# A change to a kernel

A Trainium2 kernel in raw Bass. Each change is traced through the code before it is run; then its result is given, and at the end why.

## The inputs

From the reference program:

~~~python
D_MODEL = 2048
BATCH = 1
SEQ = 256
DEPTH = 1
GLA_HEADS = 4
GLA_DK = 128
GLA_DV = 256
GLA_RANK = 16
GLA_GATE_TEMP = 16.0
GLA_CHUNK = 64
GLA_K = GLA_HEADS * GLA_DK
GLA_V = GLA_HEADS * GLA_DV
MOBA_HEADS = 8
MOBA_HD = 128
MOBA_W = MOBA_HEADS * MOBA_HD
MOBA_BLOCK = 256
MOBA_TOPK = 3
MOBA_QCHUNK = 32
IN_SIZES = (GLA_K, GLA_K, GLA_V, GLA_V, GLA_RANK, MOBA_W, MOBA_W, MOBA_W, D_MODEL, D_MODEL)
IN_WIDTH = sum(IN_SIZES)
FFN_DIM = 5632
CONV_WIDTH = 3
N_MOD = 6
EPS = 1e-6
kernel_name = "hybrid_gla_moba_convffn_block"
_drawn_inputs = setup_inputs
def setup_inputs(seed: int = 0) -> dict:
    key = jax.random.key(seed)
    ks = jax.random.split(key, 20)
    D, L = D_MODEL, DEPTH
    def w(k, shape, fan_in, s=1.0):
        return jax.random.normal(k, shape, jnp.float32) * (s * fan_in ** -0.5)
    def gain(k, shape):
        return 1.0 + 0.05 * jax.random.normal(k, shape, jnp.float32)
    return {
        "x": jax.random.normal(ks[0], (BATCH, SEQ, D), jnp.float32),
        "c": jax.random.normal(ks[1], (BATCH, D), jnp.float32),
        "w_ada": w(ks[2], (L, D, N_MOD * D), D, 0.5),
        "b_ada": 0.02 * jax.random.normal(ks[3], (L, N_MOD * D), jnp.float32),
        "g_pre_mix": gain(ks[4], (L, D)),
        "w_in": w(ks[5], (L, D, IN_WIDTH), D),
        "w_alpha_up": w(ks[6], (L, GLA_RANK, GLA_K), GLA_RANK),
        "b_alpha": 0.1 * jax.random.normal(ks[7], (L, GLA_K), jnp.float32),
        "g_gla_head": gain(ks[8], (L, GLA_DV)),
        "w_gla_out": w(ks[9], (L, GLA_V, D), GLA_V),
        "w_moba_out": w(ks[10], (L, MOBA_W, D), MOBA_W),
        "w_o": w(ks[11], (L, D, D), D),
        "g_post_mix": gain(ks[12], (L, D)),
        "g_pre_ffn": gain(ks[13], (L, D)),
        "w_up": w(ks[14], (L, D, 2 * FFN_DIM), D),
        "w_conv": w(ks[15], (L, CONV_WIDTH, 2 * FFN_DIM), CONV_WIDTH),
        "b_conv": 0.02 * jax.random.normal(ks[16], (L, 2 * FFN_DIM), jnp.float32),
        "w_down": w(ks[17], (L, FFN_DIM, D), FFN_DIM),
        "g_post_ffn": gain(ks[18], (L, D)),
    }
def setup_inputs(seed=0):
    import zlib
    import numpy as np
    out = dict(_drawn_inputs(seed))
    spreads = {}
    factors = {'b_alpha': 4.361,
     'g_gla_head': 4.412,
     'g_post_mix': 3.842,
     'g_pre_ffn': 2.85,
     'b_conv': 7.648,
     'g_post_ffn': 4.078}
    for name, (base, spread) in spreads.items():
        noise = np.random.default_rng([zlib.crc32(name.encode()), seed]).standard_normal(out[name].shape)
        drawn = base * np.exp(spread * noise) if base else spread * noise
        out[name] = __import__('jax').numpy.asarray(drawn.astype(out[name].dtype))
    for name, factor in factors.items():
        out[name] = (out[name] * factor).astype(out[name].dtype)
    return out
~~~

## The kernel

This version passes the check below. Parts that the changes do not touch are left out, as marked.

~~~python
import concourse.bass as bass
from concourse import mybir
from contextlib import ExitStack
F32 = mybir.dt.float32
F32R = mybir.dt.float32r
U8 = mybir.dt.uint8
ALU = mybir.AluOpType
ACT = mybir.ActivationFunctionType
AX = mybir.AxisListType
ds = bass.ds
P = 128
KB = 1024
def layer_kernel(nc, x, c, w_ada, b_ada, g_pre_mix, w_in, w_alpha_up, b_alpha, g_gla_head, w_gla_out,
# ... lines 14 to 16 left out
    KT = D // P
# ... lines 18 to 70 left out
    M_SH1, M_SC1, M_GT1, M_SH2, M_SC2, M_GT2 = range(6)
# ... lines 72 to 85 left out
    with ctx:
# ... lines 87 to 104 left out
        ident = at("ident", 98.25, [P])
        ones = at("ones", 98.75, [P])
        mods = at("mods", 99.25, [6, KT])
# ... lines 108 to 111 left out
        modsf = mods[:, :, :].rearrange("p m k -> p (m k)")
# ... lines 113 to 133 left out
        acc0 = at("acc0", 148, [2, 2, 512])
# ... lines 135 to 149 left out
        C = at("C", 171.5, [P])
        ssb = at("ssb", 172, [2, 3 * P])
        pT = at("pT", 175, [2, 3 * P])
        qk = at("qk", 178, [2, TOK])
        grt = at("grt", 180, [2, TOK])
        tg = at("tg", 182, [2, TOK])
        mqk = at("mqk", 184, [2, 2, TOK])
        vmv = at("vmv", 188, [TT, 512])
        ada3 = at("ada3", 196, [1, 1024])
        tmp = at("tmp", 192, [2, 2, TOK])
        acc_b = at("acc_b", 200.5, [1024])
        causal = at("causal", 204.5, [2 * TOK])
        mask8 = at("mask8", 206.5, [8, P], U8)
        side8 = at("side8", 207.5, [2, P], U8)
        mT = at("mT", 160, [KT, 2 * TOK], F32R)
        G1 = at("G1", 192, [D])
        aT = at("aT", 160, [FT, TOK])
        ps = ctx.enter_context(nc.psum_tensor("ps", [P, 8, 512], F32))
        COL_PRE1, COL_PRE2, COL_GH, COL_CONV = 96, 128, 160, 162
        COL_CB = COL_CONV + 3 * 2 * FT
        def sems(names):
            return [sem(n) for n in names.split()]
        c_in, x_in, rows_in, gate_in, xr_in, bias_in, g1_in, g2_in = sems("c_in x_in rows_in gate_in xr_in bias_in g1_in g2_in")
        arr = sems("arr0 arr1 arr2 arr3")
        unit_in = sems("unit_in0 unit_in1 unit_in2 unit_in3 unit_in4 unit_in5 unit_in6 unit_in7")
        ada_in = sems("ada_in0 ada_in1 ada_in2 ada_in3 ada_in4")
        hi_done, lo_done, used = sems("hi_done lo_done used")
        half_in, half_hi, half_lo = sems("half_in half_hi half_lo")
        pool_step, dve_step, act_step, conv_step = sems("pool_step dve_step act_step conv_step")
# ... lines 179 to 184 stand in the diff
        h2_act, h2_dve, h2_hi, h2_ready = sems("h2_act h2_dve h2_hi h2_ready")
        gate_copy, gate_add = sems("gate_copy gate_add")
        low_x, low_ready, z_done, z_abs, z_ln, la_ready, tri_done, bT_ready = sems(
            "low_x low_ready z_done z_abs z_ln la_ready tri_done bT_ready")
        cross, evac, vm_evac = sems("cross evac vm_evac")
        e_ready, exp_done, level_ready, gram_done, select_done, a01_done, a_done = sems(
            "e_ready exp_done level_ready gram_done select_done a01_done a_done")
        av_done, sq_done, root_done, rr_ready, ot_done, ott_done, tanh_done, og_f = sems(
            "av_done sq_done root_done rr_ready ot_done ott_done tanh_done og_f")
        qk_done, nb_ready, p_ready, pn_ready, pt_done, ptc_done, pv_done, om_f = sems(
            "qk_done nb_ready p_ready pn_ready pt_done ptc_done pv_done om_f")
        oo_hi, oo_ready, sig_done, gated_y, m_done, mt_done, mt_hi, mt_ready = sems(
            "oo_hi oo_ready sig_done gated_y m_done mt_done mt_hi mt_ready")
        g_done, g_ready, g_hi, g_lo, g_copied = sems("g_done g_ready g_hi g_lo g_copied")
        x_sq, z_sq, cross_sum, half_sum = sems("x_sq z_sq cross_sum half_sum")
        y_done, ysq, ysum, ysqrt, y_read, x2_ready, x2_sum, diag_ready = sems(
            "y_done ysq ysum ysqrt y_read x2_ready x2_sum diag_ready")
        cross5, up_ready, cb_done, conv_g, gelu_done, conv_done = sems("cross5 up_ready cb_done conv_g gelu_done conv_done")
        a_hi, a_ready, out_ready, out_done = sems("a_hi a_ready out_ready out_done")
        block = ctx.enter_context(nc.Block())
        def unit_buffer(u):
            return (ada, ada2, ada3)[unit_slot(u) // 2][:, unit_slot(u) % 2, :]
        def fills(w):
            return 32 * (w // 4 + 1)
        def group_pair(I, g):
            return (5 * I + g + 1) % 2
        def og_tile(t):
            return t if t < 4 else t + 4
        def om_tile(t):
# ... lines 214 to 236 left out
        def _(sp):
# ... lines 238 to 241 left out
            def load_grid(w, src, k0, kn, col, n):
                for j in range(2):
                    a, b = kn * j // 2, kn * (j + 1) // 2
                    fill(w, grid(w, n)[:, a:b, :], src[:, k0 + a:k0 + b, col:col + n])
            def load_head(I, n):
                w = W_HEAD + HEAD_N * I + n
                if n < 2:
                    dst = raw[:, w % 4, :].rearrange("p (k two n) -> p k two n", two=2, n=P)
                    for j, col in enumerate((C_GQ, C_GK)):
                        fill(w, dst[:, :, j, :], win[:, 8 * n:8 * n + 8, I * P + col:I * P + col + P])
                elif 6 <= n <= 9:
                    for j, col in enumerate((C_GV, C_MV)):
                        fill(w, grid(w, 512)[:, :, 256 * j:256 * (j + 1)], win[:, 4 * (n - 6):4 * (n - 5), I * 256 + col:I * 256 + col + 256])
# ... lines 255 to 268 left out
            for w in range(W_HEAD):
# ... lines 270 to 281 left out
                for _k in range(2):
# ... lines 283 to 323 left out
        def _(pool):
# ... lines 325 to 329 left out
            made(pool.memset(ones[:, :], 1.0))
            made(pool.memset(eps[:, :], EPS))
            made(pool.memset(ident[:, :], 0.0))
            made(pool.affine_select(out=ident[:, :], in_=ident[:, :], compare_op=ALU.not_equal, fill=1.0, base=0,
# ... lines 334 to 353 left out
            def bias_row(part, acc):
                pool.wait_ge(acc_zero, part - 3)
                pool.dma_start(acc[0:1, :], b_ada[:, PART_COL[part]:PART_COL[part] + 1024]).then_inc(bias_in, 16)
            pool.wait_ge(mod_done, 4)
# ... lines 358 to 360 left out
            for u in range(8 * KT):
                part, t = divmod(u, KT)
# ... lines 363 to 382 left out
                pool.dma_start(unit_buffer(u), wada[:, t, PART_COL[part]:PART_COL[part] + 1024]).then_inc(ada_in[unit_slot(u)], 16)
        @block.scalar
        def _(act):
            steps = [0]
            def link(ins):
                steps[0] += 1
                ins.then_inc(act_step, 1)
                act.wait_ge(act_step, steps[0])
# ... lines 391 to 394 left out
            act.dma_start(xn[:, :, :], x_v).then_inc(x_in, 16)
            act.wait_ge(c_in, 16)
            act.activation(scol[:, :], ccol[:, :], ACT.Silu).then_inc(scol_ready, 1)
            act.dma_start(rows[0:96, 0, :], b_ada[0].rearrange("(r p) -> r p", p=P)).then_inc(rows_in, 16)
            for j, g in enumerate((g_pre_mix, g_post_mix, g_pre_ffn, g_post_ffn)):
                act.dma_start(rows[KT * j:KT * (j + 1), 1, :], g[0].rearrange("(r p) -> r p", p=P)).then_inc(rows_in, 16)
            act.dma_start(rows[64:66, 1, :], g_gla_head[0].rearrange("(r p) -> r p", p=P)).then_inc(rows_in, 16)
            for j in range(3):
                act.dma_start(rows[0:2 * FT, 2 + j, :], w_conv[0, j].rearrange("(r p) -> r p", p=P)).then_inc(rows_in, 16)
            act.dma_start(rows[0:2 * FT, 5, :], b_conv[0].rearrange("(r p) -> r p", p=P)).then_inc(rows_in, 16)
            act.dma_start(walpha[0:RANK, :], w_alpha_up[0]).then_inc(gate_in, 16)
            act.dma_start(walpha[RANK:RANK + 1, :], b_alpha).then_inc(gate_in, 16)
            act.wait_ge(x_in, 16)
            act.wait_ge(pool_step, 2)
            for tt in range(TT):
                act.activation(junk[:, :], xn[:, tt, :], ACT.Square, accum_out=stat[:, tt:tt + 1]).then_inc(xsq, 1)
                act.wait_ge(xsq, tt + 1)
            act.activation(stat[:, 2:4], stat[:, 0:2], ACT.Sqrt, scale=1.0 / D, bias=eps[:, :]).then_inc(xsqrt, 1)
            act.wait_ge(colsT, 1)
            act.activation(cols[:, 0:426], ps[:, 0, 0:426], ACT.Copy).then_inc(cols_read, 1)
            act.activation(cols[:, 426:NCOL], ps[:, 1, 0:NCOL - 426], ACT.Copy).then_inc(cols_read, 1)
            act.wait_ge(cols_read, 1)
            act.activation(cols[:, COL_GH:COL_GH + 2], cols[:, COL_GH:COL_GH + 2], ACT.Copy, scale=0.5).then_inc(cols_read, 1)
            act.wait_ge(dve_step, 1)
            for tt in range(TT):
                act.activation(xn[:, tt, :], xn[:, tt, :], ACT.Copy, scale=stat[:, 2 + tt:3 + tt]).then_inc(xn_ready, 1)
            for b in range(8):
                act.wait_ge(xt_done, b + 1)
                two = ps[:, (b + 2) % 8, :].rearrange("p (k t) -> p k t", k=2)
# ... lines 424 to 429 stand in the diff
                    k = 4 * q + j
                    ins = act.activation(h32[:, j, :], xT[:, k, TOK:], ACT.Identity,
                                         bias=mods[:, M_SH1, k:k + 1], scale=mods[:, M_SC1, k:k + 1])
                ins.then_inc(h_act, 1)
                act.wait_ge(h_act, q)
                act.activation(hT[:, 4 * q:4 * q + 2, 0:TOK], h32[:, 0:2, :], ACT.Copy).then_inc(h_hi, 1)
                act.wait_ge(h_dve, q)
                act.activation(hT[:, 4 * q + 2:4 * q + 4, 0:TOK], h32[:, 2:4, :], ACT.Copy).then_inc(h_hi, 1)
            act.wait_ge(half_in, 16)
            act.activation(hi[:, 0, 0:1024], raw[:, 0, 0:1024], ACT.Copy).then_inc(half_hi, 1)
            act.wait_ge(arr[0], fills(0))
            act.activation(hi[:, 0, 1024:], raw[:, 0, 1024:], ACT.Copy).then_inc(hi_done, 1)
            act.wait_ge(mods_ready, 1)
            for k in (2, 3):
                ins = act.activation(h32[:, k, :], xT[:, k, TOK:], ACT.Identity, bias=mods[:, M_SH1, k:k + 1], scale=mods[:, M_SC1, k:k + 1])
            link(ins)
            act.activation(hT[:, 2:4, 0:TOK], h32[:, 2:4, :], ACT.Copy).then_inc(first_hi, 1)
            for w in (1, 2):
                split_hi(w)
            def gate_out(w):
                q, s = gate_at(w)
                if w != W_LOW and gate_copied(q, s):
                    cb, pair = GATE_CB[q][s], GATE_PAIR[q][s]
                    act.wait_ge(used, w + 1)
                    act.activation(GA[:, cb // 4, :, 512 * (cb % 4):512 * (cb % 4 + 1)], ps[:, 2 * pair:2 * pair + 2, :],
                                   ACT.Copy).then_inc(gate_copy, 1)
            for w in range(W_HEAD):
                if 0 < w < W_LOW:
                    gate_out(w - 1)
# ... lines 459 to 465 left out
                if w == W_LOW + 2:
# ... lines 467 to 469 left out
                    link(act.activation(zabs[:, :, :], zabs[:, :, :], ACT.Exp, scale=-1.0))
# ... lines 471 to 491 left out
            for I in range(HEADS):
                for n in range(HEAD_N):
# ... lines 494 to 525 left out
                    if n in (6, 8):
                        act.wait_ge(mod_done, 4 + I + 1)
                        for j in range(2 * n - 12, 2 * n - 8):
                            part = ps[:, 6 + j // 4, P * (j % 4):P * (j % 4 + 1)]
                            col = M_SH2 * KT + 8 * I + j
                            act.activation(part, part, ACT.Identity, accum_out=modsf[:, col:col + 1]).then_inc(part_read, 1)
# ... lines 532 to 534 left out
                    if n == 9:
                        act.wait_ge(nb_ready, I + 1)
                        for hd in range(2):
                            for qt in range(TT):
                                v = ssb[:, hd, score_cols(qt)]
                                j = 2 * hd + qt
                                act.activation(v, v, ACT.Exp, scale=SCALE, bias=stat[:, 20 + j:21 + j],
                                               accum_out=stat[:, 24 + j:25 + j]).then_inc(p_ready, 1)
                    if n == 11:
                        act.wait_ge(av_done, I + 1)
                        for t in range(TT):
                            act.activation(ot[:, t, :], ps[:, 4, DV * t:DV * (t + 1)], ACT.Square,
                                           accum_out=stat[:, 12 + t:13 + t]).then_inc(sq_done, 1)
# ... lines 548 to 584 left out
            def y_square(branch, tt, b):
                act.wait_ge(*y_bank_done(branch, tt, b))
                act.activation((junk3 if branch else junk2)[:, b, :], ps[:, 4 * tt + b, :], ACT.Square,
                               accum_out=stat[:, 32 + 4 * tt + b:33 + 4 * tt + b]).then_inc(ysq, 1)
# ... lines 589 to 605 left out
            def h2_scale(b, js):
                k0, tt, bank, slot = h2_place(b)
# ... lines 608 to 610 left out
                for j in js:
                    ins = act.activation(h32b[:, slot, j, :], ps[:, bank, P * j:P * (j + 1)], ACT.Identity,
                                         bias=mods[:, M_SH2, k0 + j:k0 + j + 1], scale=mods[:, M_SC2, k0 + j:k0 + j + 1])
                if js[-1] == 3:
                    ins.then_inc(h2_act, 1)
            def h2_round(b):
                k0, tt, bank, slot = h2_place(b)
# ... lines 618 to 622 left out
            def gated_square(b):
                act.wait_ge(y_read, 5 + b)
                act.activation(junk3[:, b, :], yt[:, 1, 512 * b:512 * (b + 1)], ACT.Square, scale=float(D) ** -0.5,
                               accum_out=stat[:, 40 + b:41 + b]).then_inc(z_sq, 1)
            act.activation(stat[:, 8:9], eps[:, :], ACT.Sqrt)
            act.wait_ge(xr_in, 16)
            act.activation(junk5[:, 0:1536], x2[:, 1, 0:1536], ACT.Square, scale=float(D) ** -0.5, accum_out=stat[:, 47:48]).then_inc(x_sq, 1)
# ... lines 630 to 635 left out
            for j in range(2):
                cs = slice(1024 * j, 1024 * (j + 1))
                act.wait_ge(x2_ready, 1 + j)
                act.activation(yt[:, 0, cs], x2[:, 0, cs], ACT.Square, accum_out=stat[:, 9 + j:10 + j]).then_inc(xsq, 1)
# ... lines 640 to 648 left out
            act.activation(yt[:, 1, 1536:], x2[:, 1, 1536:], ACT.Square, accum_out=stat[:, 43:44]).then_inc(xsq, 1)
# ... lines 650 to 666 left out
            def up_tasks(i, g, slots):
# ... lines 668 to 672 left out
                for ct in range(2):
                    f = 2 * i + FT * g + ct
                    act.activation(cv[:, ct, :], up[:, ct, 2:], ACT.Identity, scale=cols[:, ds(f + COL_CONV + 4 * FT, 1)],
# ... lines 676 to 720 left out
        def _(dve):
            steps = [0]
            def link(ins, wait=True):
                ins.then_inc(dve_step, 1)
                steps[0] += 1
                if wait:
                    linked()
                return steps[0]
# ... lines 729 to 738 left out
            def head_unit(u):
                q, t = divmod(u, KT)
                dve.wait_ge(unit_in[u % 8], 16 * (u // 8) + 16)
                a = acc0[:, q % 2, :, :].rearrange("p m n -> p (m n)")
                if t == 0:
                    ins = dve.tensor_scalar(a, adar[:, u % 8, :], scol[:, 0:1], None, ALU.mult)
                else:
                    dve.wait_ge(unit_done, u)
                    ins = dve.scalar_tensor_tensor(a, adar[:, u % 8, :], scol[:, t:t + 1], a, ALU.mult, ALU.add)
                ins.then_inc(unit_done, 1)
            ada_count = [0]
            def ada_unit():
                u = ada_count[0]
                ada_count[0] += 1
                part, t = divmod(u, KT)
                acc = acc_b if part in (1, 3, 5) else acc_a
                dve.wait_ge(ada_in[unit_slot(u)], 16 * unit_fills(u))
                if t == 0 and part < 4:
                    if part >= 2:
                        dve.wait_ge(mod_done, 4 + part - 1)
                    ins = dve.tensor_scalar(acc[:, :], unit_buffer(u), scol[:, 0:1], None, ALU.mult)
                else:
                    if t == 0:
                        dve.wait_ge(bias_in, 16 * (part - 3))
                    dve.wait_ge(ada_used, u)
                    ins = dve.scalar_tensor_tensor(acc[:, :], unit_buffer(u), scol[:, t:t + 1], acc[:, :], ALU.mult, ALU.add)
                ins.then_inc(ada_used, 1)
            def zero_acc(part):
# ... lines 767 to 774 stand in the diff
                dve.wait_ge(mods_ready, q + 1)
            def h_scale(q):
                for j in range(2, 4):
                    k = 4 * q + j
                    ins = dve.tensor_scalar(h32[:, j, :], xT[:, k, TOK:], mods[:, M_SC1, k:k + 1], mods[:, M_SH1, k:k + 1], ALU.mult, ALU.add)
                ins.then_inc(h_dve, 1)
            def h_lo(q):
                for j in range(2):
                    ks = slice(4 * q + 2 * j, 4 * q + 2 * j + 2)
                    dve.wait_ge(h_hi, 2 * q + j - 1)
                    dve.tensor_tensor(hT[:, ks, TOK:], h32[:, 2 * j:2 * j + 2, :], hT[:, ks, 0:TOK].bitcast(F32), ALU.subtract).then_inc(h_ready, 1)
            dve.memset(stat[:, 11:12], 0.0).then_inc(conv_done, 2)
            dve.wait_ge(scol_ready, 1)
            for u in range(5):
                head_unit(u)
            dve.wait_ge(xsqrt, 1)
            link(dve.reciprocal(stat[:, 2:4], stat[:, 2:4]))
            for u in range(5, KT - 1):
                head_unit(u)
            dve.wait_ge(unit_in[(KT - 1) % 8], 16 * ((KT - 1) // 8) + 16)
            dve.wait_ge(unit_done, KT - 1)
            for half, done in ((0, unit_half), (1, unit_done)):
                a = acc0[:, 0, :, 256 * half:256 * half + 256]
                unit = adar[:, (KT - 1) % 8, :].rearrange("p (m n) -> p m n", m=2)[:, :, 256 * half:256 * half + 256]
                dve.scalar_tensor_tensor(a, unit, scol[:, KT - 1:KT], a, ALU.mult, ALU.add).then_inc(done, 1)
            dve.wait_ge(cols_read, 3)
            def first_mods(half, done):
                qs = slice(2 * half, 2 * half + 2)
                dve.wait_ge(done, 1)
                link(dve.tensor_tensor(mods[:, M_SH1:M_SC1 + 1, qs], ps[:, 6 - half, 0:8].rearrange("p (m k) -> p m k", m=2)[:, :, qs],
                                       cols[:, 0:2 * KT].rearrange("p (m k) -> p m k", m=2)[:, :, qs], ALU.add))
                return dve.scalar_tensor_tensor(mods[:, M_SC1, qs], mods[:, M_SC1, qs], 1.0, cols[:, COL_PRE1 + 2 * half:COL_PRE1 + 2 * half + 2],
                                                ALU.add, ALU.mult)
            link(first_mods(0, mod_half))
            dve.wait_ge(xt_read, 8)
            for k in (0, 1):
                ins = dve.tensor_scalar(h32[:, k, :], xT[:, k, TOK:], mods[:, M_SC1, k:k + 1], mods[:, M_SH1, k:k + 1], ALU.mult, ALU.add)
            link(ins)
            link(dve.tensor_copy(hT[:, 0:2, 0:TOK], h32[:, 0:2, :]))
            dve.tensor_tensor(hT[:, 0:2, TOK:], h32[:, 0:2, :], hT[:, 0:2, 0:TOK].bitcast(F32), ALU.subtract).then_inc(h_ready, 1)
            first_mods(1, mod_done).then_inc(mods_ready, 1)
# ... lines 816 to 821 left out
            next_unit = KT
            for w, n in ((1, 3), (2, 1)):
                split_lo(w)
                for _k in range(n):
                    head_unit(next_unit)
                    next_unit += 1
# ... lines 828 to 833 left out
                    dve.wait_ge(level_ready, 8 * I + p - 1)
                if p == 0:
                    dve.tensor_tensor(e[:, 0:P], v[:, P - 1:P].to_broadcast([P, P]), v[:, 0:P], ALU.subtract)
                    last = dve.tensor_copy(e[:, P:2 * P], v[:, P:2 * P])
                else:
                    half = 2 ** (p - 1)
                    dve.tensor_tensor(spread(e, 0, half, p), spread(v, half - 1, P + 1, p, 0), spread(v, 0, P + half, p), ALU.subtract)
                    last = dve.tensor_tensor(spread(e, P, half, p), spread(v, P, half - P, p), spread(v, P + half, -P - 1, p, 0), ALU.subtract)
                last.then_inc(e_ready, 1)
            def first_decays(I):
                level_decay(I, 0)
                level_decay(I, 1)
            def gate_out(w):
                q, s = gate_at(w)
                if w != W_LOW and not gate_copied(q, s) and not gate_stays(q, s):
                    cb, pair = GATE_CB[q][s], GATE_PAIR[q][s]
                    g = GA[:, cb // 4, :, 512 * (cb % 4):512 * (cb % 4 + 1)]
                    dve.wait_ge(used, w + 1)
                    dve.wait_ge(gate_copy, copies_through(min(q, 1), 7))
                    dve.tensor_tensor(g, g, ps[:, 2 * pair:2 * pair + 2, :], ALU.add).then_inc(gate_add, 1)
            LAST_UNITS = (4, 12, 20)
            for w in range(W_HEAD):
                q, s = gate_at(w)
                if w > W_LOW:
                    gate_out(w)
                if w == W_LOW:
                    link(dve.memset(galow[0:32, :], 1.0))
                    dve.wait_ge(low_x, 2)
                    link(dve.tensor_tensor(galow[0:RANK, :], ps[0:RANK, 7, 0:TOK], galow_x[0:RANK, :], ALU.add))
# ... lines 863 to 874 stand in the diff
                if w in LAST_UNITS:
                    gate_out(w)
                split_lo(w + 3)
                if w == W_LOW:
                    dve.wait_ge(pool_step, 24)
                    dve.tensor_copy(mask8[:, 0, :], maskf[:, 0, :])
                    dve.tensor_tensor(mask8[:, 1:8, :], maskf[:, 1:8, :], maskf[:, 0:7, :], ALU.subtract)
                    link(dve.tensor_scalar(side8[:, :, :], causal[:, :].rearrange("p (t k) -> p t k", t=TT)[:, :, 0:P], 0.0, None, ALU.is_lt))
                if w == W_LOW + 3:
                    dve.wait_ge(z_abs, 1)
                    link(dve.tensor_scalar(zmin[:, :, :], ps[:, 6:8, :], 0.0, None, ALU.min))
                    dve.wait_ge(z_ln, 1)
                    dve.tensor_tensor(loga[:, :, :], zmin[:, :, :], zabs[:, :, :], ALU.subtract).then_inc(la_ready, 1)
                if w == W_LOW + 7:
                    dve.wait_ge(tri_done, 1)
                    dve.tensor_copy(bT[:, :, :].rearrange("p h t -> p (h t)"), ps[:, 6:8, :].rearrange("p b n -> p (b n)")).then_inc(bT_ready, 1)
                    dve.wait_ge(bT_ready, 1)
                    dve.memset(C[:, :], 0.0).then_inc(a_done, 1)
                    first_decays(0)
                for k in range(UNITS_3.get(w, 0)):
                    ada_unit()
            def level_operands(I, p):
                e, m = eb[:, p % 2, :], Mb[:, p % 2, :]
                half = 2 ** max(p - 1, 0)
                dve.wait_ge(exp_done, 8 * I + p + 1)
                if p >= 2:
                    dve.wait_ge(gram_done, 9 * I + p)
                if p == 0:
# ... lines 903 to 928 left out
            def tail(prev, n):
                if n == 1:
                    dve.wait_ge(tanh_done, prev + 1)
                    link(dve.scalar_tensor_tensor(tg[:, :, :], tg[:, :, :], 1.0, grt[:, :, :], ALU.add, ALU.mult), wait=False)
# ... lines 933 to 943 left out
            for I in range(HEADS):
                for n in range(HEAD_N):
# ... lines 946 to 958 left out
                    if n == 9:
                        for hd in range(2):
                            dve.wait_ge(qk_done, 2 * I + hd + 1)
                            link(dve.tensor_tensor(ssb[:, hd, 0:3 * P], ps[:, 6 + hd, 0:3 * P], causal[:, 0:3 * P], ALU.add))
                            for qt in range(TT):
                                link(dve.reduce_max(stat[:, 16 + 2 * hd + qt:17 + 2 * hd + qt], ssb[:, hd, score_cols(qt)], AX.X),
                                     wait=hd == 1 and qt == 1)
                        dve.tensor_scalar(stat[:, 20:24], stat[:, 16:20], -SCALE, None, ALU.mult).then_inc(nb_ready, 1)
                    if n == 2:
                        a_zero = link(dve.memset(A[:, 0:3:2, :], 0.0), wait=False)
                    if 3 <= n <= 10:
# ... lines 970 to 974 left out
                        if n == 10:
                            dve.wait_ge(p_ready, 4 * I + 4)
                            link(dve.reciprocal(stat[:, 28:32], stat[:, 24:28]), wait=False)
# ... lines 978 to 1039 left out
            def gate_row(k, G, bank, sem_in):
# ... lines 1041 to 1043 left out
                dve.tensor_tensor(G[:, cs], ps[:, bank:bank + 2, :].rearrange("p b n -> p (b n)"), G[:, cs], ALU.mult).then_inc(g_ready, 1)
            for kt in range(KT - 3):
# ... lines 1046 to 1048 left out
                if kt == 2:
                    dve.wait_ge(g_done, 1)
                    zero_acc(6)
                    dve.tensor_copy(ones_r[:, :], ones[:, :])
# ... lines 1053 to 1057 left out
                if kt == 4:
                    dve.wait_ge(part_read, 8 * HEADS)
                    link(dve.tensor_tensor(mods[:, M_SH2:M_GT2, :], mods[:, M_SH2:M_GT2, :],
                                           cols[:, M_SH2 * KT:5 * KT].rearrange("p (m k) -> p m k", m=2), ALU.add))
                    dve.scalar_tensor_tensor(mods[:, M_SC2, :], mods[:, M_SC2, :], 1.0, cols[:, COL_PRE2:COL_PRE2 + KT],
                                             ALU.add, ALU.mult).then_inc(mods_ready, 1)
            def y_sum(branch, tt):
                if tt:
                    dve.wait_ge(ysq, 8 * branch + 7)
                    link(dve.reduce_sum(stat[:, 5:6], stat[:, 36:39], AX.X))
# ... lines 1068 to 1071 left out
            def y_factor(branch, tt):
                dve.wait_ge(ysqrt, TT * branch + tt + 1)
                root = stat[:, 39:40] if tt else stat[:, 4:5]
                link(dve.reciprocal(stat[:, 4 + tt:5 + tt], root))
# ... lines 1076 to 1083 left out
            def token_scale(tt):
                dve.wait_ge(xsqrt, tt + 2)
                link(dve.reciprocal(stat[:, 6 + tt:7 + tt], stat[:, 43:44] if tt else stat[:, 10:11]))
                dve.tensor_scalar(diag[:, tt, :], ident[:, :], stat[:, 6 + tt:7 + tt], None, ALU.mult).then_inc(diag_ready, 1)
            def h2_scale(b, js):
                k0, tt, bank, slot = h2_place(b)
# ... lines 1090 to 1092 left out
                for j in js:
                    ins = dve.tensor_scalar(h32b[:, slot, j, :], ps[:, bank, P * j:P * (j + 1)], mods[:, M_SC2, k0 + j:k0 + j + 1],
                                            mods[:, M_SH2, k0 + j:k0 + j + 1], ALU.mult, ALU.add)
                if js[-1] == 3:
                    ins.then_inc(h2_dve, 1)
            def h2_lo(b):
                k0, tt, bank, slot = h2_place(b)
# ... lines 1100 to 1126 left out
            link(dve.tensor_scalar(stat[:, 14:15], stat[:, 47:48], EPS, None, ALU.add))
            dve.wait_ge(cross_sum, 3)
            link(dve.reduce_sum(stat[:, 13:14], stat[:, 44:47], AX.X))
# ... lines 1130 to 1133 left out
            link(dve.reduce_sum(stat[:, 12:13], stat[:, 40:43], AX.X))
            link(dve.scalar_tensor_tensor(stat[:, 15:16], stat[:, 12:13], stat[:, 5:6], stat[:, 13:14], ALU.mult, ALU.add))
            link(dve.scalar_tensor_tensor(stat[:, 16:17], stat[:, 15:16], stat[:, 5:6], stat[:, 14:15], ALU.mult, ALU.add))
# ... lines 1137 to 1156 left out
            link(dve.memset(up[:, :, 0:2], 0.0))
# ... lines 1158 to 1161 left out
            def row_unit(part, first, i, s):
                u0 = KT * part - 2 * first
                dve.wait_ge(ada_in[s], i * 16 + (16 * unit_fills(u0 + s + 2 * first) - 16 * first))
                dve.wait_ge(bias_in, 16 * (part - 3))
# ... lines 1166 to 1241 left out
        def _(pe):
            def mm(out_, lhsT, rhs, start=True, stop=True):
                return pe.matmul(out_, lhsT, rhs, start=start, stop=stop)
            def weights_still(k, acts, k0, kn, bank, remainders, before=None):
                for j in range(8):
                    if before:
                        before(k0 + j)
                    for ct in range(2):
                        mm(ps[:, bank + ct, :], hi[:, k, 256 * j + P * ct:256 * j + P * (ct + 1)], acts[:, k0 + j, :], k0 + j == 0, False)
                pe.wait_ge(lo_done, remainders)
                for j in range(8):
                    for ct in range(2):
                        ins = mm(ps[:, bank + ct, TOK:], lo[:, k, 256 * j + P * ct:256 * j + P * (ct + 1)], acts[:, k0 + j, 0:TOK],
                                 False, k0 + j == kn - 1)
                return ins
            def tokens_still(k, acts, k0, bank, first, last, remainders, before=None):
                for j in range(4):
                    if before:
                        before(k0 + j)
                    for tt in range(TT):
                        w_hi = hi[:, k, 512 * j:512 * (j + 1)]
                        mm(ps[:, bank + tt, :], acts[:, k0 + j, P * tt:P * (tt + 1)], w_hi, first and j == 0, False)
                        mm(ps[:, bank + tt, :], acts[:, k0 + j, TOK + P * tt:TOK + P * (tt + 1)], w_hi, False, False)
                pe.wait_ge(lo_done, remainders)
                for j in range(4):
                    for tt in range(TT):
                        ins = mm(ps[:, bank + tt, :], acts[:, k0 + j, P * tt:P * (tt + 1)], lo[:, k, 512 * j:512 * (j + 1)], False, last and j == 3)
                return ins
            def one_row_tile(k, acts, first, last_, tt, remainders, blocks=range(4)):
                a_hi_, a_lo_ = acts[:, P * tt:P * (tt + 1)], acts[:, TOK + P * tt:TOK + P * (tt + 1)]
                for b in blocks:
                    mm(ps[:, 4 * tt + b, :], a_hi_, hi[:, k, 512 * b:512 * (b + 1)], first, False)
                    mm(ps[:, 4 * tt + b, :], a_lo_, hi[:, k, 512 * b:512 * (b + 1)], False, False)
                pe.wait_ge(lo_done, remainders)
                for b in blocks:
                    ins = mm(ps[:, 4 * tt + b, :], a_hi_, lo[:, k, 512 * b:512 * (b + 1)], False, last_)
                return ins
            def last_four(b, w0, acts, k0, freed):
                cs = slice(512 * b, 512 * (b + 1))
                for j in range(4):
                    k = (w0 + j) % 4
                    a_hi_, a_lo_ = acts[:, k0 + j, P:2 * P], acts[:, k0 + j, TOK + P:TOK + 2 * P]
                    mm(ps[:, 4 + b, :], a_hi_, hi[:, k, cs], False, False)
                    mm(ps[:, 4 + b, :], a_lo_, hi[:, k, cs], False, False)
                    ins = mm(ps[:, 4 + b, :], a_hi_, lo[:, k, cs], False, j == 3)
                    if freed is not None and b == 3:
                        ins.then_inc(freed, 1)
                return ins
            pe.wait_ge(pool_step, 4)
            pe.wait_ge(rows_in, 160)
            pe.transpose(ps[:, 0, 0:96], rows[0:96, 0, :], ident[0:96, 0:96])
            pe.transpose(ps[:, 0, 96:162], rows[0:66, 1, :], ident[0:66, 0:66])
            nc_ = 2 * FT
            for j in range(3):
                pe.transpose(ps[:, 0, COL_CONV + nc_ * j:COL_CONV + nc_ * (j + 1)], rows[0:nc_, 2 + j, :], ident[0:nc_, 0:nc_])
            pe.transpose(ps[:, 1, 0:nc_], rows[0:nc_, 5, :], ident[0:nc_, 0:nc_]).then_inc(colsT, 1)
            pe.wait_ge(xn_ready, TT)
            for b in range(8):
                if b == 6:
                    pe.wait_ge(cols_read, 2)
                for j in range(2):
                    for tt in range(TT):
                        k = 2 * b + j
                        ins = pe.transpose(ps[:, (b + 2) % 8, TOK * j + P * tt:TOK * j + P * (tt + 1)], xn[:, tt, P * k:P * (k + 1)], ident[:, :])
                ins.then_inc(xt_done, 1)
            def spare(n):
                for j in range(n):
# ... lines 1309 to 1317 stand in the diff
                pe.wait_ge(unit_done, u)
                spare(1)
            pe.wait_ge(unit_half, 1)
            for j in (0, 1, 4, 5):
                ins = mm(ps[:, 6, j:j + 1], acc0[:, 0, j // 4, P * (j % 4):P * (j % 4 + 1)], ones[:, 0:1])
            ins.then_inc(mod_half, 1)
            first_sums(0, (2, 3, 6, 7), 5)
            spare(2)
            def first_slot():
                for half in range(2):
                    pe.wait_ge(*((hi_done, 1) if half else (half_hi, 1)))
                    pe.wait_ge(h_ready, half + 1)
                    for k in (2 * half, 2 * half + 1):
                        w_hi = hi[:, 0, 512 * k:512 * (k + 1)]
                        for tt in range(TT):
                            mm(ps[:, tt, :], hT[:, k, P * tt:P * (tt + 1)], w_hi, k == 0, False)
                            mm(ps[:, tt, :], hT[:, k, TOK + P * tt:TOK + P * (tt + 1)], w_hi, False, False)
                    pe.wait_ge(*((lo_done, 1) if half else (half_lo, 1)))
                    for k in (2 * half, 2 * half + 1):
                        for tt in range(TT):
                            ins = mm(ps[:, tt, :], hT[:, k, P * tt:P * (tt + 1)], lo[:, 0, 512 * k:512 * (k + 1)], False, k == 3)
                return ins
            for w in range(W_HEAD):
                q, s = gate_at(w)
                if w == 0:
                    first_slot().then_inc(used, 1)
                    continue
                if w == W_LOW:
                    pe.wait_ge(hi_done, w + 1)
                    pe.wait_ge(lo_done, w + 1)
                    for k in range(KT):
                        if k >= 12 and k % 2 == 0:
                            pe.wait_ge(h_ready, k // 2 + 1)
                        ins = mm(ps[:, 7, :], hi[:, w % 4, P * k:P * (k + 1)], hT[:, k, :], k == 0, k == KT - 1)
                    ins.then_inc(used, 1)
                    continue
                fresh = q == 0 or s >= 3
                if s >= 3:
                    if gate_copied(q, s - 3):
                        pe.wait_ge(gate_copy, copies_through(q, s - 3))
                    else:
                        pe.wait_ge(gate_add, adds_through(q, s - 3))
                pe.wait_ge(hi_done, w + 1)
                def h_is_ready(k):
                    if k % 2 == 0:
                        pe.wait_ge(h_ready, k // 2 + 1)
                tokens_still(w % 4, hT, 4 * q, 2 * GATE_PAIR[q][s], fresh, q == 3 or not gate_stays(q, s), w + 1,
                             h_is_ready if s == 0 else None).then_inc(used, 1)
                if q < 3 and s == 6:
                    if q == 0:
                        pe.wait_ge(unit_done, 2 * KT - 1)
                        spare(1)
                    first_sums(q + 1)
                if w == W_LOW + 2:
                    pe.wait_ge(low_ready, 1)
                    pe.wait_ge(gate_in, 32)
                    for tt in range(TT):
                        ins = mm(ps[:, 6 + tt, :], galow[0:RANK + 1, P * tt:P * (tt + 1)], walpha[0:RANK + 1, :])
                    ins.then_inc(z_done, 1)
                if w == W_LOW + 6:
                    pe.wait_ge(la_ready, 1)
                    pe.wait_ge(pool_step, 26)
                    for h in range(HEADS):
                        for tt in range(TT):
                            col = TOK * (h % 2) + P * tt
                            ins = mm(ps[:, 6 + h // 2, col:col + P], loga[:, tt, P * h:P * (h + 1)], (tri_back if tt else tri)[:, :])
                    ins.then_inc(tri_done, 1)
            def gram(I, p):
                bank = 4 if p % 2 else 5
                pe.wait_ge(level_ready, 8 * I + p + 1)
                if p == 0:
                    if I:
                        pe.wait_ge(og_f, I)
                    mm(ps[:, 5, 0:P], Mb[:, 0, 0:P], Mb[:, 0, P:]).then_inc(gram_done, 1)
# ... lines 1392 to 1396 left out
                mm(ps[:, bank, 0:P], Mb[:, p % 2, 0:P], Mb[:, p % 2, P:]).then_inc(gram_done, 1)
            def causal_product(out_, values, weights):
                mm(out_, values[0], weights[:, 0:2 * P], True, False)
                return mm(out_[:, P:2 * P], values[1], weights[:, 2 * P:3 * P], False, True)
            def tail(prev, n):
                if n == 0:
                    for hd in range(2):
                        pe.wait_ge(pn_ready, 2 * prev + hd + 1)
                        for j in range(3):
                            ins = pe.transpose(ps[:, 6 + hd, P * j:P * (j + 1)], ssb[:, hd, P * j:P * (j + 1)], ident[:, :])
                        ins.then_inc(pt_done, 1)
                if n == (1 if prev < HEADS - 1 else 0):
                    pe.wait_ge(ot_done, 2 * prev + 2)
                    for e in range(2):
                        for t in range(TT):
                            ins = pe.transpose(ps[:, 5, TOK * e + P * t:TOK * e + P * (t + 1)], ot[:, t, P * e:P * (e + 1)], ident[:, :])
# ... lines 1413 to 1419 left out
            for I in range(HEADS):
                for n in range(HEAD_N):
# ... lines 1422 to 1439 left out
                    if n == 3:
                        pe.wait_ge(evac, 5 * I + 2)
                        for t in range(TT):
                            ts = slice(P * t, P * (t + 1))
                            ins = mm(ps[:, 4, ts], qk[:, 1, ts], qk[:, 0, ts])
# ... lines 1445 to 1447 left out
                    if n == 5:
# ... lines 1449 to 1452 left out
                        for j in range(8):
                            ins = pe.transpose(ps[:, 6 + j // 4, P * (j % 4):P * (j % 4 + 1)], acc[:, P * j:P * (j + 1)], ident[:, :])
                        ins.then_inc(mod_done, 1)
                    if n == 9:
                        pe.wait_ge(evac, 5 * I + 4)
                        pe.wait_ge(part_read, 8 * I + 8)
                        for hd in range(2):
                            for qt in range(TT):
                                ins = mm(ps[:, 6 + hd, score_cols(qt)], mqk[:, 0, hd, P * qt:P * (qt + 1)], mqk[:, 1, hd, 0:P * (qt + 1)])
                            ins.then_inc(qk_done, 1)
                    if n == 11:
                        pe.wait_ge(vm_evac, I + 1)
                        pe.wait_ge(a_done, I + 2)
                        mm(ps[:, 4, 0:DV], A[:, 0, :], vmv[:, 0, 0:DV])
                        mm(ps[:, 4, DV:2 * DV], A[:, 1, :], vmv[:, 0, 0:DV], True, False)
                        mm(ps[:, 4, DV:2 * DV], A[:, 2, :], vmv[:, 1, 0:DV], False, True).then_inc(av_done, 1)
            def merged_T(cb):
                pe.wait_ge(m_done, cb + 1)
                for j in range(4):
                    for tt in range(TT):
                        col = TOK * (j % 2) + P * tt
                        ins = pe.transpose(ps[:, mt_bank(cb) + j // 2, col:col + P],
                                           GA[:, 0, tt, 512 * cb + P * j:512 * cb + P * (j + 1)], ident[:, :])
# ... lines 1476 to 1500 left out
            def row_sums(acc, bank):
                for b in range(2):
                    ins = mm(ps[:, bank + b, :], ones[:, :], acc[:, 512 * b:512 * (b + 1)])
# ... lines 1504 to 1538 left out
            def scaled_T(b):
                k0, tt, bank, slot = h2_place(b)
                for j in range(4):
                    ins = mm(ps[:, bank, P * j:P * (j + 1)], x2[:, tt, P * (k0 + j):P * (k0 + j + 1)], diag[:, tt, :])
# ... lines 1543 to 1547 left out
            for j in range(2):
                mm(ps[:, h2_place(1)[2], :], mT[:, 0, 0:P], mT[:, 0, :])
# ... lines 1550 to 1557 left out
            def up_pass(i, sums=None, order=range(4)):
                for p_, n in enumerate(order):
# ... lines 1560 to 1565 left out
                    if sums is not None and n == 0:
                        pe.wait_ge(g_lo, sums - 5)
                        for b in range(2):
                            bank = (4 if sums == 6 else 6) + b
                            mm(ps[:, bank, :], ones_r[:, :], asp[:, b, :], True, False)
                            ins = mm(ps[:, bank, :], ones_r[:, :], asp[:, 2 + b, :], False, True)
# ... lines 1572 to 1620 left out
~~~

## The check

Each version is built for the chip and then run in the instruction-level simulator with its race detector on. The run must end, and the outputs must be finite and agree with the reference within bounds. A version can fail by a data race, a semaphore race, a deadlock, NaN or inf, wrong values, a read of memory that it has not written, or a refusal by the build. The simulator fills memory that was never written with NaN and refuses most reads of bytes that still belong to an earlier tile.

## Change 1, to the kernel above

~~~diff
--- before.py
+++ after.py
@@ -179,6 +179,7 @@
         unit_done, ada_used, acc_zero, mod_done, mods_ready, part_read = sems(
             "unit_done ada_used acc_zero mod_done mods_ready part_read")
         unit_half, mod_half, first_hi = sems("unit_half mod_half first_hi")
+        shift_turned, sum_read = sems("shift_turned sum_read")
         scol_ready, xsq, xsqrt, xn_ready, colsT, cols_read = sems("scol_ready xsq xsqrt xn_ready colsT cols_read")
         xt_done, xt_read, h_act, h_dve, h_hi, h_ready = sems("xt_done xt_read h_act h_dve h_hi h_ready")
         x2t_done = sems("x2t_even x2t_odd")
@@ -424,6 +425,11 @@
                 act.activation(xT[:, 2 * b:2 * b + 2, TOK:TOK + P], two[:, :, 0:P], ACT.Copy)
                 act.activation(xT[:, 2 * b:2 * b + 2, TOK + P:], two[:, :, P:2 * P][:, :, ::-1], ACT.Copy).then_inc(xt_read, 1)
             def h_part(q):
+                for m, turned, n in ((0, shift_turned, q), (1, mod_done, q + 1)):
+                    act.wait_ge(turned, n)
+                    for j in range(4):
+                        part, col = ps[:, 6 + m, P * j:P * (j + 1)], KT * m + 4 * q + j
+                        act.activation(part, part, ACT.Identity, accum_out=modsf[:, col:col + 1]).then_inc(sum_read, 1)
                 act.wait_ge(mods_ready, q + 1)
                 act.wait_ge(h_ready, 2 * q)
                 for j in range(2):
@@ -767,8 +773,8 @@
                 dve.memset((acc_b if part == 5 else acc_a)[:, :], 0.0).then_inc(acc_zero, 1)
             def shift_and_scale(q):
                 qs = slice(4 * q, 4 * q + 4)
-                dve.wait_ge(mod_done, q + 1)
-                link(dve.tensor_tensor(mods[:, M_SH1:M_SC1 + 1, qs], ps[:, 6, 8 * q:8 * q + 8].rearrange("p (m k) -> p m k", m=2),
+                dve.wait_ge(sum_read, 8 * q)
+                link(dve.tensor_tensor(mods[:, M_SH1:M_SC1 + 1, qs], mods[:, M_SH1:M_SC1 + 1, qs],
                                        cols[:, 0:2 * KT].rearrange("p (m k) -> p m k", m=2)[:, :, qs], ALU.add))
                 dve.scalar_tensor_tensor(mods[:, M_SC1, qs], mods[:, M_SC1, qs], 1.0, cols[:, COL_PRE1 + 4 * q:COL_PRE1 + 4 * q + 4],
                                          ALU.add, ALU.mult).then_inc(mods_ready, 1)
@@ -863,12 +869,17 @@
                     dve.tensor_tensor(galow[0:RANK, :], galow[0:RANK, :], galow_lo[0:RANK, :], ALU.add).then_inc(low_ready, 1)
                 if 0 < w < W_LOW and w - 1 not in LAST_UNITS:
                     gate_out(w - 1)
-                if w == 5 or (q in (1, 2) and s == 6):
+                if w == 13:
+                    head_unit(next_unit)
+                    next_unit += 1
+                if w in (5, 13, 22):
                     shift_and_scale(q + 1)
                     h_scale(q + 1)
-                if q < 3 and s == 6:
+                    if w != 22:
+                        head_unit(next_unit)
+                        next_unit += 1
                     h_lo(q + 1)
-                for _k in range(4 if w in LAST_UNITS else 0 if w - 1 in LAST_UNITS else 2):
+                for _k in range(4 if w in LAST_UNITS else 0 if w - 1 in LAST_UNITS or w == 14 else 1 if w == 6 else 2):
                     if next_unit < 4 * KT:
                         head_unit(next_unit)
                         next_unit += 1
@@ -1309,9 +1320,15 @@
                     mm(ps[:, 7, :], ident[:, :], xn[:, 0, 512 * j:512 * (j + 1)])
             def first_sums(q, columns=range(8), bank=6):
                 pe.wait_ge(unit_done, KT * q + KT)
-                for j in columns:
-                    ins = mm(ps[:, bank, 8 * q + j:8 * q + j + 1], acc0[:, q % 2, j // 4, P * (j % 4):P * (j % 4 + 1)], ones[:, 0:1])
-                ins.then_inc(mod_done, 1)
+                if q == 0:
+                    for j in columns:
+                        ins = mm(ps[:, bank, j:j + 1], acc0[:, 0, j // 4, P * (j % 4):P * (j % 4 + 1)], ones[:, 0:1])
+                    ins.then_inc(mod_done, 1)
+                    return
+                for m in range(2):
+                    for j in range(4):
+                        ins = pe.transpose(ps[:, 6 + m, P * j:P * (j + 1)], acc0[:, q % 2, m, P * j:P * (j + 1)], ident[:, :])
+                    ins.then_inc(mod_done if m else shift_turned, 1)
             pe.wait_ge(xt_read, 6)
             spare(1)
             for u in (KT - 3, KT - 2, KT - 1):
~~~

### Trace

1. The hunks, in order.
   - Two semaphores are added, `shift_turned` and `sum_read`.
   - `h_part(q)` on ACT gains eight in-place Identity activations on `ps[:, 6 + m, ...]`, with `accum_out` into `modsf`. They touch banks 6 and 7 and increment `sum_read`.
   - `shift_and_scale(q)` waits `sum_read` 8q instead of `mod_done` q+1, and reads `mods` in place of bank 6.
   - In the DVE loop, the q=2 part moves from w=14 to w=13, `h_lo` follows `h_scale`, and head units are redistributed.
   - `first_sums(q)` for q>0 becomes eight PE transposes into banks 6 and 7, with `shift_turned` after m=0 and `mod_done` after m=1.

2. Arithmetic of the sums. A transpose of `acc0[:, q % 2, m, P*j:P*(j+1)]` puts accumulator columns on partitions. A free-axis sum over 128 elements then equals the old product with `ones[:, 0:1]`. The column `KT * m + 4 * q + j` is `mods[:, m, 4q+j]`; for q=1, m=1, j=0 it is 20, which is `M_SC1`, k=4. DVE then adds `cols` over the same slice. The operands are fp32 PSUM on ACT, which is legal, with `accum_out` in SBUF. The value closes.

3. Head unit counts. The printed lines give KT=16, then 3 and 1 units, so 20 before the main loop (lines 828 to 833 are left out).
   - w=0..3 add 2 each, giving 28, and w=4 adds 4, giving 32.
   - At w=5, `shift_and_scale(1)` needs PE's `unit_done` 32, which is met. Unit 32 follows, giving 33.
   - w=6 adds 1, giving 34. w=7..11 give 44, and w=12 gives 48.
   - w=13 issues unit 48, then the shift (PE needs 48, met), then unit 49, giving 50. w=14 adds 0, still 50.
   - w=15..19 give 60, and w=20 gives 64. The q=3 sums need 64, which is met.
   
   The total matches the old one.

4. Does unit 48, issued before the wait, overwrite something PE still reads? It writes `acc0[:, 1]`, and `first_sums(2)` reads `acc0[:, 0]`. The last reader of `acc0[:, 1]` was `first_sums(1)`, and DVE passed `sum_read` 8 behind it at w=5. Unit 32 writes `acc0[:, 0]`, last read by `first_sums(0)`, behind `mod_done`. Both close.

5. Can DVE at w=13 hang, since PE turns only after its own w=14?
   - PE w=14 needs `lo_done` 15, and `split_lo(14)` ran at DVE w=11.
   - Its pair needs the s=3 part, w=11, whose `gate_out(11)` runs at DVE w=12.
   - PE then waits `unit_done` 48, already issued. ACT needs `mod_done` 3, then gives `sum_read` 16.
   
   The call site of `h_part` on ACT is left out. If it is at w=14, its `gate_out(13)` needs at most `used` 14, which PE gives. `h_lo(2)` waits `h_hi` 3 and 4. ACT gives these after `mods_ready` 3 and `h_dve` 2, both issued by DVE before `h_lo`. No cycle shows in the printed lines. The SP order of the unit loads is left out.

6. Are banks 6 and 7 reused safely between q=1 and q=2? `first_sums(2)` comes after PE w=8, whose `h_is_ready` waits `h_ready` 3. That increment comes from `h_lo(1)`, after DVE waited `sum_read` 8. So the ACT accesses of q=1 are finished. The same chain through `h_ready` 5 at w=16 protects `first_sums(3)`. While ACT sums bank 6, PE may transpose into bank 7, a different bank. `spare(1)` on bank 7 at w=6 precedes the q=1 transposes on the PE queue. These close.

7. What writes bank 7 next after `first_sums(3)`? The low product at `W_LOW` does: `mm(ps[:, 7, :], hi[...], hT[:, k, :], k == 0, ...)`. The old sums used bank 6 only, so bank 7 carried no such reader. W_LOW has to be placed. The old condition `q in (1, 2) and s == 6`, replaced by 13 and 22, puts w=22 at q=2, s=6, and w=23 at s=7. The low product waits `h_ready` itself for k >= 12, which a preceding q=3, s=0 product would have made redundant. W_LOW is therefore taken as 24, ahead of q=3.

8. Which PE waits lie between `first_sums(3)`, issued after w=22, and the k=0 matmul?
   - At w=23: `hi_done` 24, `lo_done` 24, and the evacuation of s=4, which is w=20. DVE does that one, if it is its own, at w=20 in `LAST_UNITS`.
   - At w=24: `hi_done` 25 and `lo_done` 25.
   - The wait `if k >= 12 and k % 2 == 0: pe.wait_ge(h_ready, ...)` comes only at k=12, after twelve matmuls into bank 7.
   
   Nothing waits on `sum_read`.

9. Could `hi_done` 25 or `lo_done` 25 stand behind the ACT sums after all? `split_lo(w + 3)` at DVE w=21 issues the split of 24, before `shift_and_scale(3)` at w=22. So `lo_done` 25 does not follow the q=3 sums through DVE. The remainder needs the rounded high part. `split_hi(24)` must therefore precede the `mods_ready` 4 wait in `h_part(3)`, or the passing code would itself have stopped: DVE would sit at w=21 while ACT waited for w=22. The bodies of the splits are left out, but a remainder taken before its high part would have no value. The new sums stand at the head of the same `h_part` call, so `split_hi(24)` precedes them too. Both counts can be complete while ACT has yet to touch bank 7.

10. Following it forward: PE transposes the m=1 blocks into bank 7 and increments `mod_done` to 4. ACT, after four accesses to bank 6, reads and rewrites the four 128-column pieces of bank 7. Meanwhile PE does w=23 in banks of another pair and starts the low product with `start=True` over all 512 columns of bank 7. PE program order covers the transposes but not the ACT accesses. The Trainium skill's PSUM page says TensorE writing and ScalarE reading or writing one bank and quadrant at once is a collision, with no arbitration. The many matmuls of w=23 may give ACT enough time, but elapsed time is no semaphore order. An ACT write landing late would also corrupt the low sum.

11. Bank 6 after q=3: the z product at W_LOW+2 waits `low_ready`, which DVE issues after passing `sum_read` 24 at w=22. Bank 6 is ordered. Only bank 7's low product goes ahead of such a wait.

12. Weighing: the sums, unit counts and waits close on the printed lines. The fault met first is the unordered pair on bank 7, between the q=3 scale sums on ACT and the first twelve low-rank matmuls on PE. It holds on every schedule as a missing order, whatever the timing. The remaining doubt is the unprinted value of W_LOW and the unprinted ACT call site. The forecast is a data race.

Verdict before the run: it fails with a data race (chance of passing: 13 in 100).

### Result

The version failed with a data race.

~~~text
PsumBankConflict: PSUM bank conflict (core 0): PE WRITE(ps) and the earlier Activation WRITE(ps) both use PSUM bank 7, partitions 0-31, and nothing orders them: the earlier instruction is Activation instruction #108 and engine PE is only synchronized with Activation instructions through #100.
Prior Instruction I-1241 : ACT Activation out=[dt.float32@ps_set+3968:[[4096, 128], [1, 128]], dt.float32@mods_63_set+31:[[96, 128], [1, 1]]] in=[dt.float32@ps_set+3968:[[4096, 128], [1, 128]], 0, 1, 0] func=ActivationFunctionType.Identity  update:S[sum_read]++1
Current Instruction I-5243 :  PE Matmult wait:S[lo_done]>=25 out=[dt.float32@ps_set+3584:[[4096, 128], [1, 512]]] in=[dt.float32r@hT_52_set:[[8192, 128], [1, 512]], dt.float32r@hi_51_set:[[8192, 128], [1, 128]]] start_tensor_calc=True stop_tensor_calc=False tile_size=(128, 128) tile_position=(0, 0) 
~~~

## Trying a fix

Step 8 found this. Activation #108 writes bank 7 from offset 3968 (j=3) and `mods` column 31, hence q=3, m=1. PE's `lo_done` 25 matmul lacks order behind it. A `sum_read` 24 wait before that low product supplies it.

~~~diff
--- before.py
+++ after.py
@@ -1363,4 +1363,5 @@
                     pe.wait_ge(hi_done, w + 1)
                     pe.wait_ge(lo_done, w + 1)
+                    pe.wait_ge(sum_read, 24)
                     for k in range(KT):
                         if k >= 12 and k % 2 == 0:
~~~

Three rounds of eight sums give `sum_read` 24, so all bank 7 accesses end before the low product. The new wait should not deadlock: PE has already issued the fourth `mod_done`, and the product's own later `h_ready` waits depend on the same sums. Step 6 orders the earlier rounds, and `low_ready` orders the z product. A later fault, hidden until now in left-out lines, remains possible but unlikely. Chance of passing: 89 in 100.

The patched version passed the check.

The run confirms that the missing order was the fault and that nothing behind it stops the check; the patched version was not run on a chip. The patch cures it: the count is reached only with the last bank 7 sum. It gives up overlap of those sums with the low product's first twelve matmuls. Lifting the `h_ready` 7 wait ahead of the k loop would also order them, because DVE gives that count after its own wait for `sum_read` 24; that form was not run.

## Why change 1 failed

The rule that decides the case is the message's: accesses by two engines to a shared bank and quadrant need an order. The Trainium skill's PSUM page says that TensorE writing against a ScalarE access there raises an error, with reads mostly wrong and ScalarE's writes mostly dropped. A run on a chip is harmed where the two overlap, and also where the low product's first matmul goes ahead of a sum; neither was tried on a chip.

Before the change ACT did no sums in bank 7 ahead of the low product: the q > 0 products lay in bank 6 and DVE read them.

The trace in hindsight. The forecast of a data race was right, and steps 7 to 10 decided it.

One phrase in step 7 is false: "The old sums used bank 6 only". The second half of q = 0 went to bank 5, through `first_sums(0, (2, 3, 6, 7), 5)`. Bank 7 still had no sums, so the finding stands.

Step 7 inferred `W_LOW` as 24; the message's `lo_done` >= 25, being `w + 1`, settles it. Step 9 inferred the place of `split_hi(24)`, which stands in left-out lines, and the message bears out its consequence. Step 10's "banks of another pair" for w=23 rested on the unprinted `GATE_PAIR`. The patched version passed with step 6's chains as they stood.

To carry over. When a change moves a reduction to another engine or another PSUM bank, find the accesses by other engines to the same bank and quadrant, before and after it, and check that a chain of waits orders each of them. A wait placed partway through a loop does not cover the matmuls ahead of it.
